# Retuning how many gathered expert rows are placed around the last dense softmax in the static work order

A Trainium2 kernel in raw Bass, reviewed for correctness before it was run.

## The reference

~~~python
import math
import jax, jax.numpy as jnp
from jax import lax
import numpy as np
D_MODEL = 1024
BATCH = 1
SEQ = 512
DEPTH = 1
CHUNK = 64
EPS = 1e-6
SSD_WIDTH = D_MODEL // 2
SSD_HEAD_DIM = 64
SSD_HEADS = SSD_WIDTH // SSD_HEAD_DIM
SSD_GROUPS = 2
SSD_HEADS_PER_GROUP = SSD_HEADS // SSD_GROUPS
SSD_STATE = 128
CONV_WIDTH = 4
SSD_CONV_CH = SSD_WIDTH + 2 * SSD_GROUPS * SSD_STATE
DIFF_WIDTH = D_MODEL - SSD_WIDTH
DIFF_HEADS = 4
DIFF_VDIM = DIFF_WIDTH // DIFF_HEADS
DIFF_QKDIM = DIFF_VDIM // 2
ROPE_DIM = DIFF_QKDIM // 4
ROPE_THETA = 500000.0
Q_BLOCK = 128
QK_COLS = DIFF_HEADS * 2 * DIFF_QKDIM
SPLITS = (SSD_WIDTH,
          SSD_WIDTH + SSD_CONV_CH,
          SSD_WIDTH + SSD_CONV_CH + SSD_HEADS,
          SSD_WIDTH + SSD_CONV_CH + SSD_HEADS + QK_COLS,
          SSD_WIDTH + SSD_CONV_CH + SSD_HEADS + 2 * QK_COLS)
IN_COLS = SPLITS[-1] + DIFF_WIDTH
MIX_WIDTH = SSD_WIDTH + DIFF_WIDTH
PEER_HEADS = 8
N_KEYS = 128
N_EXPERTS = N_KEYS * N_KEYS
PEER_KEY_DIM = 256
PEER_HALF = PEER_KEY_DIM // 2
PEER_TOPK = 16
PEER_TOKEN_BLOCK = 128
kernel_name = "hybrid_ssd_diffattn_peer_block"
def rmsnorm(x, w):
    xf = x.astype(jnp.float32)
    y = xf * lax.rsqrt(jnp.mean(xf * xf, axis=-1, keepdims=True) + EPS)
    return (y * w.astype(jnp.float32)).astype(x.dtype)
def rotary_tables(seq):
    inv = jnp.power(ROPE_THETA, -jnp.arange(0, ROPE_DIM, 2, dtype=jnp.float32) / ROPE_DIM)
    ang = jnp.arange(seq, dtype=jnp.float32)[:, None] * inv[None, :]
    return jnp.cos(ang), jnp.sin(ang)
def partial_rotary(x, cos, sin):
    half = ROPE_DIM // 2
    c = cos[:, None, None, :]
    s = sin[:, None, None, :]
    xf = x.astype(jnp.float32)
    x1, x2, xp = xf[..., :half], xf[..., half:ROPE_DIM], xf[..., ROPE_DIM:]
    out = jnp.concatenate([x1 * c - x2 * s, x1 * s + x2 * c, xp], axis=-1)
    return out.astype(x.dtype)
def causal_depthwise_conv(u, w, b):
    out = lax.conv_general_dilated(
        u, w[:, None, :].astype(u.dtype), window_strides=(1,),
        padding=[(CONV_WIDTH - 1, 0)],
        dimension_numbers=('NWC', 'WIO', 'NWC'),
        feature_group_count=u.shape[-1])
    return out + b.astype(u.dtype)
def ssd_branch(z, xbc, dt_raw, conv_w, conv_b, dt_bias, a_log, d_skip, norm_w):
    f32 = jnp.float32
    b, s, _ = z.shape
    nc = s // CHUNK
    G, HG = SSD_GROUPS, SSD_HEADS_PER_GROUP
    xbc = jax.nn.silu(causal_depthwise_conv(xbc, conv_w, conv_b))
    xs, bm, cm = jnp.split(xbc, [SSD_WIDTH, SSD_WIDTH + G * SSD_STATE], axis=-1)
    xs = xs.reshape(b, nc, CHUNK, G, HG, SSD_HEAD_DIM).astype(f32)
    bm = bm.reshape(b, nc, CHUNK, G, SSD_STATE).astype(f32)
    cm = cm.reshape(b, nc, CHUNK, G, SSD_STATE).astype(f32)
    dt = jax.nn.softplus(dt_raw.astype(f32) + dt_bias.astype(f32)).reshape(b, nc, CHUNK, G, HG)
    a = -jnp.exp(a_log.astype(f32)).reshape(G, HG)
    a_cs = jnp.cumsum(dt * a, axis=2)
    xdt = xs * dt[..., None]
    seg = a_cs[:, :, :, None] - a_cs[:, :, None, :]
    causal = jnp.tril(jnp.ones((CHUNK, CHUNK), dtype=bool))[:, :, None, None]
    decay = jnp.exp(jnp.where(causal, seg, -jnp.inf))
    cb = jnp.einsum('bclgn,bcsgn->bclsg', cm, bm)
    y_diag = jnp.einsum('bclsg,bclsgh,bcsghp->bclghp', cb, decay, xdt)
    decay_to_end = jnp.exp(a_cs[:, :, -1:] - a_cs)
    states = jnp.einsum('bclgn,bclgh,bclghp->bcghpn', bm, decay_to_end, xdt)
    chunk_decay = jnp.exp(a_cs[:, :, -1])
    def step(carry, inp):
        st, dc = inp
        return carry * dc[..., None, None] + st, carry
    init = jnp.zeros_like(states[:, 0])
    _, prev = lax.scan(step, init, (jnp.moveaxis(states, 1, 0), jnp.moveaxis(chunk_decay, 1, 0)))
    prev = jnp.moveaxis(prev, 0, 1)
    y_off = jnp.einsum('bclgn,bcghpn,bclgh->bclghp', cm, prev, jnp.exp(a_cs))
    y = y_diag + y_off + xs * d_skip.astype(f32).reshape(G, HG)[:, :, None]
    y = y.reshape(b, s, SSD_WIDTH)
    y = (y * jax.nn.silu(z.astype(f32))).reshape(b, s, G, SSD_WIDTH // G)
    y = y * lax.rsqrt(jnp.mean(y * y, axis=-1, keepdims=True) + EPS)
    y = y.reshape(b, s, SSD_WIDTH) * norm_w.astype(f32)
    return y.astype(z.dtype)
def diff_attention(q, k, v, qn_w, kn_w, lq1, lk1, lq2, lk2, subln_w, lambda_init, cos, sin):
    f32 = jnp.float32
    b, s, _ = q.shape
    nb = s // Q_BLOCK
    q = q.reshape(b, s, DIFF_HEADS, 2, DIFF_QKDIM)
    k = k.reshape(b, s, DIFF_HEADS, 2, DIFF_QKDIM)
    vf = v.reshape(b, s, DIFF_HEADS, DIFF_VDIM).astype(f32)
    q = partial_rotary(rmsnorm(q, qn_w), cos, sin).astype(f32)
    kf = partial_rotary(rmsnorm(k, kn_w), cos, sin).astype(f32)
    lam = (jnp.exp(jnp.sum(lq1.astype(f32) * lk1.astype(f32)))
           - jnp.exp(jnp.sum(lq2.astype(f32) * lk2.astype(f32))) + lambda_init)
    qb = jnp.moveaxis(q.reshape(b, nb, Q_BLOCK, DIFF_HEADS, 2, DIFF_QKDIM), 1, 0)
    k_chunk = jnp.arange(s) // CHUNK
    scale = DIFF_QKDIM ** -0.5
    def block(args):
        qi, i = args
        q_chunk = (i * Q_BLOCK + jnp.arange(Q_BLOCK)) // CHUNK
        mask = k_chunk[None, :] <= q_chunk[:, None]
        sc = jnp.einsum('bqhjd,bkhjd->bhjqk', qi, kf) * scale
        p = jax.nn.softmax(jnp.where(mask, sc, -jnp.inf), axis=-1)
        attn = p[:, :, 0] - lam * p[:, :, 1]
        return jnp.einsum('bhqk,bkhd->bqhd', attn, vf)
    o = lax.map(block, (qb, jnp.arange(nb)))
    o = jnp.moveaxis(o, 0, 1).reshape(b, s, DIFF_HEADS, DIFF_VDIM)
    o = rmsnorm(o, subln_w) * (1.0 - lambda_init)
    return o.reshape(b, s, DIFF_WIDTH).astype(v.dtype)
def peer_ffn(x, w_q, sub_keys, u, v):
    f32 = jnp.float32
    b, s, d = x.shape
    tb = PEER_TOKEN_BLOCK
    xt = x.reshape((b * s) // tb, tb, d)
    K = PEER_TOPK
    def block(xb):
        q = (xb @ w_q).reshape(tb, PEER_HEADS, 2, PEER_HALF).astype(f32)
        sc = jnp.einsum('thjd,hjnd->thjn', q, sub_keys.astype(f32))
        s_half, i_half = lax.top_k(sc, K)
        cand = (s_half[:, :, 0, :, None] + s_half[:, :, 1, None, :]).reshape(tb, PEER_HEADS, K * K)
        cand_idx = (i_half[:, :, 0, :, None] * N_KEYS + i_half[:, :, 1, None, :]).reshape(tb, PEER_HEADS, K * K)
        top_s, top_pos = lax.top_k(cand, K)
        idx = jnp.take_along_axis(cand_idx, top_pos, axis=-1)
        g = jax.nn.softmax(top_s, axis=-1)
        u_sel = u[idx]
        v_sel = v[idx]
        h = jax.nn.gelu(jnp.einsum('td,thkd->thk', xb, u_sel).astype(f32), approximate=False)
        return jnp.einsum('thk,thkd->td', (g * h).astype(xb.dtype), v_sel)
    out = lax.map(block, xt)
    return out.reshape(b, s, d).astype(x.dtype)
def setup_inputs(seed: int = 0) -> dict:
    key = jax.random.key(seed)
    ks = jax.random.split(key, 24)
    f32 = jnp.float32
    nrm = lambda k, shape, sc: jax.random.normal(k, shape, f32) * sc
    L = DEPTH
    dt0 = jnp.exp(jax.random.uniform(ks[5], (L, SSD_HEADS), f32) * (math.log(0.1) - math.log(0.001)) + math.log(0.001))
    return {
        'x': nrm(ks[0], (BATCH, SEQ, D_MODEL), 1.0),
        'mix_norm_w': 1.0 + nrm(ks[1], (L, D_MODEL), 0.05),
        'w_in': nrm(ks[2], (L, D_MODEL, IN_COLS), D_MODEL ** -0.5),
        'conv_w': nrm(ks[3], (L, CONV_WIDTH, SSD_CONV_CH), CONV_WIDTH ** -0.5),
        'conv_b': nrm(ks[4], (L, SSD_CONV_CH), 0.02),
        'dt_bias': dt0 + jnp.log(-jnp.expm1(-dt0)),
        'a_log': jnp.log(jax.random.uniform(ks[6], (L, SSD_HEADS), f32, 1.0, 16.0)),
        'd_skip': 1.0 + nrm(ks[7], (L, SSD_HEADS), 0.1),
        'ssd_norm_w': 1.0 + nrm(ks[8], (L, SSD_WIDTH), 0.05),
        'q_norm_w': 1.0 + nrm(ks[9], (L, DIFF_QKDIM), 0.05),
        'k_norm_w': 1.0 + nrm(ks[10], (L, DIFF_QKDIM), 0.05),
        'lambda_q1': nrm(ks[11], (L, DIFF_QKDIM), 0.1),
        'lambda_k1': nrm(ks[12], (L, DIFF_QKDIM), 0.1),
        'lambda_q2': nrm(ks[13], (L, DIFF_QKDIM), 0.1),
        'lambda_k2': nrm(ks[14], (L, DIFF_QKDIM), 0.1),
        'subln_w': 1.0 + nrm(ks[15], (L, DIFF_VDIM), 0.05),
        'w_out': nrm(ks[16], (L, MIX_WIDTH, D_MODEL), MIX_WIDTH ** -0.5),
        'ffn_norm_w': 1.0 + nrm(ks[17], (L, D_MODEL), 0.05),
        'peer_w_q': nrm(ks[18], (L, D_MODEL, PEER_HEADS * PEER_KEY_DIM), D_MODEL ** -0.5),
        'peer_sub_keys': nrm(ks[19], (L, PEER_HEADS, 2, N_KEYS, PEER_HALF), PEER_HALF ** -0.5),
        'peer_u': nrm(ks[20], (L, N_EXPERTS, D_MODEL), D_MODEL ** -0.5),
        'peer_v': nrm(ks[21], (L, N_EXPERTS, D_MODEL), 0.5),
    }
def reference(x, mix_norm_w, w_in, conv_w, conv_b, dt_bias, a_log, d_skip, ssd_norm_w,
              q_norm_w, k_norm_w, lambda_q1, lambda_k1, lambda_q2, lambda_k2, subln_w,
              w_out, ffn_norm_w, peer_w_q, peer_sub_keys, peer_u, peer_v):
    cos, sin = rotary_tables(x.shape[1])
    for layer in range(DEPTH):
        lambda_init = 0.8 - 0.6 * math.exp(-0.3 * layer)
        hn = rmsnorm(x, mix_norm_w[layer])
        proj = hn @ w_in[layer]
        z, xbc, dt_raw, q, k, v = jnp.split(proj, SPLITS, axis=-1)
        y_ssd = ssd_branch(z, xbc, dt_raw, conv_w[layer], conv_b[layer], dt_bias[layer],
                           a_log[layer], d_skip[layer], ssd_norm_w[layer])
        y_diff = diff_attention(q, k, v, q_norm_w[layer], k_norm_w[layer], lambda_q1[layer],
                                lambda_k1[layer], lambda_q2[layer], lambda_k2[layer],
                                subln_w[layer], lambda_init, cos, sin)
        x = x + jnp.concatenate([y_ssd, y_diff], axis=-1) @ w_out[layer]
        x = x + peer_ffn(rmsnorm(x, ffn_norm_w[layer]), peer_w_q[layer], peer_sub_keys[layer],
                         peer_u[layer], peer_v[layer])
    return x
_drawn_inputs = setup_inputs
def setup_inputs(seed=0):
    import zlib
    import numpy as np
    out = dict(_drawn_inputs(seed))
    spreads = {}
    factors = {}
    for name, (base, spread) in spreads.items():
        noise = np.random.default_rng([zlib.crc32(name.encode()), seed]).standard_normal(out[name].shape)
        drawn = base * np.exp(spread * noise) if base else spread * noise
        out[name] = __import__('jax').numpy.asarray(drawn.astype(out[name].dtype))
    for name, factor in factors.items():
        out[name] = (out[name] * factor).astype(out[name].dtype)
    return out
~~~

## The kernel before

This version passed the check below.

Parts that the change does not touch are left out, as marked.

~~~python
import math
import numpy as np
import concourse.bass as bass
from concourse import mybir
from contextlib import ExitStack
F32 = mybir.dt.float32
I32 = mybir.dt.int32
U32 = mybir.dt.uint32
BF16 = mybir.dt.bfloat16
ALU = mybir.AluOpType
ACT = mybir.ActivationFunctionType
AXX = mybir.AxisListType.X
P = 128
SEQ, DM = 512, 1024
NB = SEQ // P
KC = DM // P
HALF = 512
SSDW, HD, NH, NG, NST = 512, 64, 8, 2, 128
HPG = NH // NG
STRIP = 32
CONVW, CONVC = 4, 1024
CB = CONVC // P
DH, QKD, VD = 4, 64, 128
RD = 8
EPS = 1e-6
LAMBDA_INIT = 0.8 - 0.6 * math.exp(-0.3 * 0)
PH, TOPK, NKEY, NEXP = 8, 16, 128, 128 * 128
NSLOT = PH * TOPK
NEG = -3.0e38
NHALFW = 4
RING = 5
LAG = 44
MORE = 8
HB = NB // 2
HT = HB * P
UNIT = 2 * TOPK
NUNIT = HB * NSLOT // UNIT
NTOK = 4
NGRP = HT // NTOK
FIRSTJ = 64
EXTRA = P // PH
FEW = HT - EXTRA
FEWG = FEW // NTOK
LATE = 5
WARM = 12
ACT_FROM = 0, 0
COL_Z, COL_XBC, COL_DT, COL_Q, COL_K, COL_V = 0, 512, 1536, 1544, 2056, 2568
IN_TILES = (COL_XBC, COL_XBC + 512, COL_Z, COL_Q, COL_K, COL_V)
R_DTB, R_ALOG, R_D, R_QN, R_KN, R_L = 0, 8, 16, 24, 88, 152
NROW = R_L + 4 * 64
C_ID, C_IOTA, C_TRI, C_COS, C_SIN = 0, 128, 256, 384, 384 + NB * RD
NCONST = C_SIN + NB * RD
V_MIX, V_SSD, V_SUB, V_CW, V_CB = 0, 8, 12, 13, 13 + CB * CONVW
V_FIRST = V_CB + CB
V_FFN = V_FIRST + TOPK
V_SUM = V_FFN + KC
V_HEAD = V_SUM + NH
V_TOKEN = V_HEAD + PH
NCOLP = V_TOKEN + EXTRA
COVER = (0, 2, 16), (2, 4, 8), (4, 8, 4), (8, 16, 2)
NCAND = sum((end - first) * n for first, end, n in COVER)
FIRST_OF = [sum((min(a, end) - first) * n for first, end, n in COVER if first < a) for a in range(TOPK)]
def bc(ap, axis, n):
    a = ap.unsqueeze(axis)
    shape = list(a.shape)
    shape[axis] = n
    return a.broadcast_to(shape)
def row_stream():
    s = []
    for q in range(LATE * UNIT + LAG):
        n, k = q // UNIT, q % UNIT
        if n < LATE:
            s.append(("ru", q))
        if 0 < n <= LATE and k == LAG - UNIT - 4:
            s += [("e", n - 1), ("hg", n - 1)]
        if 0 < n <= LATE and k == LAG - UNIT:
            s.append(("w", n - 1))
        if q >= LAG:
            s.append(("rv", q - LAG))
        if n < LATE and k == UNIT - 1:
            s.append(("H", n))
    for n in range(LATE, NUNIT):
        s += [("ru", n * UNIT + k) for k in range(UNIT)] + [("e", n), ("H", n), ("hg", n), ("w", n)]
        s += [("rv", n * UNIT + k) for k in range(UNIT)]
    return s
def work_order():
    on = lambda names, b: [(n, b) for n in names.split()]
    many = lambda name, first, end: [(name, i) for i in range(first, end)]
    stream = row_stream()
    place = [0]
    def rows(m):
        out = []
        while place[0] < len(stream) and (m or stream[place[0]][0] not in ("ru", "rv")):
            item = stream[place[0]]
            m -= item[0] in ("ru", "rv")
            out.append(item)
            place[0] += 1
        return out
    extra_left = many("eu", 0, EXTRA)
    def extra(m):
        out = extra_left[:m]
        del extra_left[:m]
        return out
    o = many("x", 0, 4) + on("dt", 0) + many("x", 4, 5) + on("dt", 1) + many("cv", 0, 1) + many("x", 5, 6)
    o += many("cv", 1, 2) + many("x", 6, 7) + many("cv", 2, 4) + many("x", 7, 8) + on("acs", 0) + many("cv", 4, 8) + on("hl ea", 0)
    o += on("z", 0) + on("z", 1) + on("D S1 M", 0) + on("q", 0) + on("q", 1) + on("S2", 0) + on("k", 0) + on("S3", 0) + on("D", 1)
    o += on("S1 M", 1) + on("qs q1", 0) + on("k", 1) + on("S2", 1) + on("q2", 0) + on("ks k1", 0) + on("v", 0) + on("S3", 1)
    o += on("k2", 0) + on("v", 1) + many("qt", 0, 4)
    def attention(first, end, after, between):
        out = on("A", first) + on("A", first + 1) + between[:1] + on("c", first) + between[1:]
        for i in range(first, end):
            ended = [0] if i == DH else []
            out += on("B", i)
            for b in ended:
                out += on("N", b)
            if i + 2 < end:
                out += on("A", i + 2)
            if i + 1 < end:
                out += on("c", i + 1)
            for b in ended:
                out += on("n2", b)
            then = after.get(i, [])
            ahead = ended or i == 6
            out += then[:1] + on("C", i) if ahead else on("C", i)
            if (i + 1) % DH == 0:
                out += on("nq", i // DH)
            out += then[1:] if ahead else then
        return out
    def second_attention(first, end, after, between):
        out = on("m A", first) + on("m A", first + 1) + on("E", first) + between[:1] + on("c", first) + between[1:]
        for i in range(first, end):
            out += on("B", i)
            if first < i + 1 < end - 1:
                out += on("E", i + 1)
            if i + 1 < end:
                out += on("c", i + 1)
            if i + 2 < end:
                out += on("m A", i + 2)
            then = after.get(i, [])
            if i == 13:
                out += then[:1] + on("E", 15) + on("N", 2) + then[1:2] + on("n2", 2) + on("C", i) + then[2:]
            elif i > 13:
                out += then[:1] + on("C", i)
                out += on("nq", i // DH) if i == 15 else []
                out += then[1:]
            else:
                out += on("C", i)
                out += on("nq", i // DH) if i == 11 else []
                out += then
        return out
    after = {i: many("x", 9 + i, min(10 + i, 16)) for i in range(8)}
    after[4] += on("T", 0)
    after[7] += on("N n2", 1) + on("R0", 0) + on("T", 1) + many("cv", 8, 10) + on("R1 Q", 0) + many("cv", 10, 12)
    after[7] += on("R0", 1) + many("cv", 12, 14) + on("F", 0) + on("R1 Q", 1) + on("U", 0) + on("F", 1) + on("k", 2)
    after[7] += on("U", 1) + on("k", 3)
    o += attention(0, 8, after, on("x", 8))
    def pick(n):
        b, q = n // 4, n % 4
        h = b * PH + 2 * q
        return many("r", h, h + 2) + on("t", h) + on("y yc", n)
    o += many("cv", 14, 16) + many("W", 0, 4) + many("K", 0, 2) + on("ks k1", 1) + many("W", 4, 8) + many("K", 2, 4)
    o += pick(0) + on("z", 2) + on("D", 2) + on("k2", 1) + on("S1", 2) + on("z", 3) + many("qt", 4, 6) + rows(3) + on("M", 2) + rows(6)
    o += on("q", 2) + on("S2", 2) + on("q", 3) + on("S3", 2) + on("D", 3) + rows(4) + on("S1", 3) + rows(2) + on("M", 3) + on("qs q1", 1) + rows(1)
    o += on("v", 2) + on("q2", 1) + on("v", 3) + rows(2) + on("S2", 3) + many("qt", 6, 8) + on("S3", 3) + rows(1)
    at_start = many("W", 8, 9) + rows(2)
    first, second, sums, keys, columns = pick(1)
    between = {9: [first], 10: [second, sums], 11: [keys], 12: [columns] + rows(1)}
    after = {}
    for i in range(8, 16):
        after[i] = many("W", i + 1, min(i + 2, 16)) + (between[i] if i in between else rows({8: 3, 13: 1, 14: 3, 15: 0}[i]))
    after[15] = on("T", 2)
    after[15] += rows(2) + on("N n2", 3) + rows(2) + on("R0", 2) + on("T", 3) + rows(4) + on("R0", 3) + rows(5) + on("R1 Q", 2)
    after[15] += rows(4) + on("F", 2) + rows(1) + on("R1 Q", 3) + many("K", 4, 6) + on("F", 3) + on("U", 2) + many("K", 6, 8) + on("U", 3) + many("kc", 6, 8) + rows(7)
    o += second_attention(8, 16, after, at_start)
    o += many("W", 16, 20) + many("K", 8, 10) + pick(2) + rows(7) + many("W", 20, 24) + many("K", 10, 12)
    o += rows(12) + many("W", 24, 28) + many("K", 12, 14) + pick(3) + rows(9) + many("W", 28, 32) + on("gl", 0) + many("K", 14, 16)
    def cost(item):
        kind, n = item
        if kind == "yc":
            return 4.5 if n >= NUNIT else 2.5
        if kind == "y":
            return 2.5 if n >= NUNIT else 1.9
        return {"r": 3.0, "t": 3.2, "ru": 1.22, "rv": 1.25, "H": 0.2, "xi": 0.5, "w": 0.6, "ws": 1.0, "oh": 1.0}.get(kind, 0.0)
    work = []
    for n in (9, 11, 13, 15):
        h = 4 * (n // 2)
        for q, item in enumerate(many("r", h, h + 4)):
            work += [item] + rows(3)
            if (n, q) == (13, 1):
                work += on("ws", 2)
        work += on("t", h) + rows(2) + on("t", h + 2) + rows(2)
        work += on("y", n) + rows(2) + on("yc", n) + rows(1)
        if n in (11, 15):
            work += on("e", n)
    first, second, sums, keys, columns = pick(4)
    work += on("xi", 0) + rows(1) + [first] + on("xi", 1) + on("sel", 0) + rows(9) + on("oh", 0) + [second] + rows(3) + on("oh", 1) + [sums, keys, columns]
    work += rows(1) + on("ws", 3)
    spent, w = 0.0, 0
    for j in range(FIRSTJ):
        o += on("gl", j) if j else []
        o += on("ye", (j - 4) // 2) if j in (4, 6) else []
        while w < len(work) and spent < 3.36 * (j + 1):
            o.append(work[w])
            spent += cost(work[w])
            w += 1
    o += work[w:]
    o += on("ye", 2)
    g = 0
    for k, j in enumerate(range(FIRSTJ, NKEY)):
        if 0 < g < NGRP - 1:
            o += on("oh", g + 1)
        o += rows(1)
        if k >= 3:
            o += [("gm", n) for n in range(max(0, g - 3), g) if ("gm", n) not in o]
        o += on("gl", j) + on("og", g)
        o += on("eh", 2) if k == 57 else []
        g += 1
        if k == 2:
            o += on("sel", 1)
        o += on("gw", j - 1)
        o += rows(1 + (k % 4 == 0) - (k % 6 == 5))
        o += extra(1) if k % 3 == 0 and k >= 3 else []
        if k in (52, 54):
            o += on("eh", (k - 52) // 2)
    o += on("gm", NGRP - 1) + on("gw", NKEY - 1)
    first, second, sums, keys, columns = pick(LATE)
    o += rows(2) + [first] + rows(2) + [second] + rows(1) + [sums] + rows(1) + [keys] + rows(1) + [columns]
    for n in range(LATE + 1, NUNIT):
        first, second, sums, keys, columns = pick(n)
        o += rows(14) + [first] + rows(14) + [second] + rows(6) + [sums] + rows(6) + [keys] + rows(6) + [columns] + rows(18)
    o += rows(NSLOT * 2 * HB) + many("fin", 0, 2)
    return o
def block_program(nc, x, x_t, w_in, w_dt, w_out, w_q, keys_t, u, u_t, v, rows, ffn_w, cols, consts, out, away, x_kept):
    ctx = ExitStack()
    with ctx:
        def sb(name, shape, dt=F32):
            return ctx.enter_context(nc.sbuf_tensor(name, shape, dt))
        def sem(name):
            return ctx.enter_context(nc.semaphore(name))
        X = sb("X", [P, NB, DM])
        Y = sb("Y", [P, NB, DM])
        T8 = sb("T8", [P, 2, KC, HT])
        BIG = sb("BIG", [P, NKEY * HT])
        place = [0]
        first_of = {}
        def part(n, name=None):
            if name:
                first_of[name] = place[0]
            place[0] += n
            return BIG[:, place[0] - n:place[0]]
        W = part(NHALFW * 4 * HALF).rearrange("p (a n) -> p a n", a=NHALFW)
        XBC = part(CB * (HT + CONVW - 1), "XBC").rearrange("p (c n) -> p c n", c=CB)
        ROWS = part(NROW)
        ONES = part(P)
        TRIC = part(NCONST - 2 * P)
        Q2F = part(2 * PH * HT)
        Q2 = Q2F.rearrange("p (a n) -> p a n", n=HT)
        XC = Q2F[:, 0:CB * HT].rearrange("p (c n) -> p c n", c=CB)
        Z = Q2F[:, CB * HT:CB * HT + 2 * HALF].rearrange("p (b n) -> p b n", b=2)
        Q = Q2F[:, CB * HT + 2 * HALF:].rearrange("p (b n) -> p b n", b=2)
        K = part(2 * HALF, "K").rearrange("p (b n) -> p b n", b=2)
        QT = part(DH * HT, "QT").rearrange("p (h n) -> p h n", h=DH)
        DABF = part(DM)
        DAB = DABF.rearrange("p (h n) -> p h n", n=P)
        FW = DABF
        SEGF = part(DM, "SEG")
        SEG = SEGF.rearrange("p (g n) -> p g n", g=NG)
        AT = SEGF[:, 0:SEQ]
        DTT = SEGF[:, 0:SEQ]
        PPF = part(4 * HALF, "PP")
        PP = PPF.rearrange("p (a j n) -> p a j n", a=2, j=2)
        XS, XDT, XDTE = PPF[:, 0:SSDW], PPF[:, SSDW:2 * SSDW], PPF[:, 2 * SSDW:3 * SSDW]
        BM = PPF[:, 3 * SSDW:3 * SSDW + NG * NST]
        CBM = PPF[:, 3 * SSDW + NG * NST:].rearrange("p (g n) -> p g n", g=NG)
        ST = part(SSDW, "ST")
        TMP = part(2 * HALF).rearrange("p (a n) -> p a n", a=2)
        FREEJ = -(-place[0] // HT)
        place[0] = FREEJ * HT
        SCA0 = part(4 * HALF).rearrange("p (a n) -> p a n", a=4)
        V = part(NB * HALF, "V").rearrange("p (b n) -> p b n", b=NB)
        KT = part(DH * SEQ).rearrange("p (h n) -> p h n", h=DH)
        SCA1 = part(4 * HALF).rearrange("p (a n) -> p a n", a=4)
        SC = [SCA0, SCA1, V, KT]
        SCR = BIG[:, place[0]:]
        SCRJ = place[0] // HT
        HBUF = BIG[:, :].rearrange("p (j t) -> p j t", t=HT)
        ISELS = SCR[:, 1152:1664].rearrange("p (b j k) -> p b j k", b=HB, j=2)
        CONST = sb("CONST", [P, 2 * P])
        COLS = sb("COLS", [P, NCOLP])
        IDENT = CONST[:, C_ID:C_ID + P]
        IOTA = CONST[:, C_IOTA:C_IOTA + NKEY]
        TRI = TRIC[:, 0:P]
        COS, SIN = TRIC[:, P:P + NB * RD], TRIC[:, P + NB * RD:P + 2 * NB * RD]
        SS = sb("SS", [P, 8 * NB])
        DT = sb("DT", [P, NB, NH])
        DTS = sb("DTS", [P, 6, NB * NH])
        DA = sb("DA", [P, NB, NH])
        ACS = sb("ACS", [P, NB, 2 * NH])
        EACS = sb("EACS", [P, NB, NH])
        DTE = sb("DTE", [P, NB, NH])
        CD = sb("CD", [P, NB, NH])
        AH = sb("AH", [P, NH])
        OF_HEAD, OF_TOKEN = COLS[:, V_HEAD:V_HEAD + PH], COLS[:, V_TOKEN:V_TOKEN + EXTRA]
        EIDX = DA[:, :, :].rearrange("p b h -> p (b h)")[:, 0:TOPK].bitcast(I32)
        EIDXF = CD[:, :, :].rearrange("p b h -> p (b h)")[:, 0:TOPK]
        EH = DT[:, :, :].rearrange("p b h -> p (b h)")[:, 0:TOPK]
        EHM = DTS[:, 0:4, :].rearrange("p m n -> p (m n)").rearrange("p (h k) -> p h k", k=TOPK)
        EHT = ACS[:, :, :].rearrange("p b n -> p (b n)")[:, 0:EXTRA]
        UV = sb("UV", [P, RING, DM])
        SMALL = sb("SMALL", [P, 64])
        MX = sb("MX", [P, 2, 2])
        NMX = sb("NMX", [P, 2, 2])
        SUMS = sb("SUMS", [P, DH * NB, 2])
        RS = sb("RS", [P, 3, DH])
        NSQ = sb("NSQ", [P, NB, NG + DH])
        LAM = sb("LAM", [P, 6])
        LT = TMP[:, 0, 0:QKD]
        DIAG = TMP[:, 0, 0:2 * P].rearrange("p (b n) -> p b n", n=P)
        XW = Y[:, 0:2, :].rearrange("p b (c n) -> p (b c) n", n=HT)
        NORM0 = TMP[:, 1, 0:HT]
        SQT = Q2F[:, 0:KC * HT].rearrange("p (c n) -> p c n", n=HT)
        WC = sb("WC", [P, 8])
        G = sb("G", [P, NB, NSLOT])
        IDX = sb("IDX", [P, HB, NSLOT], I32)
        H = sb("H", [P, 2, UNIT])
        HG = sb("HG", [P, 2, UNIT])
        KT3 = sb("KT3", [P, 4, HT])
        EALL, EOWN, ETOK = KT3[:, 0, P:2 * P], KT3[:, 1, P:2 * P], KT3[:, 2, P:2 * P]
        SQ = KT3[:, :, :].rearrange("p (b a) n -> p b (a n)", b=2)
        SC_BACK = T8[:, 1].rearrange("p c n -> p (c n)").rearrange("p (a n) -> p a n", a=4)
        def pick_space(kind):
            nh = 4 if kind == 2 else 2
            m, place = (KT3[:, :, :].rearrange("p a n -> p (a n)") if kind == 1 else SCR[:, 0:1152]), [0]
            def part(n):
                place[0] += n
                return m[:, place[0] - n:place[0]]
            table = KT3[:, :, :].rearrange("p a n -> p (a n)") if kind == 2 else part(HALF)
            cand = table[:, HALF - nh * NCAND:HALF] if kind == 1 else part(nh * NCAND)
            return (table.bitcast(BF16), cand.rearrange("p (h c) -> p h c", c=NCAND),
                    part(2 * nh * TOPK).rearrange("p (h j k) -> p h j k", j=2, k=TOPK),
                    part(64 * (kind < 2)).rearrange("p (j k) -> p j k", j=2),
                    part(nh * TOPK).rearrange("p (h k) -> p h k", k=TOPK),
                    part(nh * TOPK).bitcast(U32).rearrange("p (h k) -> p h k", k=TOPK),
                    part(2 * nh * TOPK).bitcast(U32).rearrange("p (h m) -> p h m", m=2 * TOPK),
                    part(5 * nh * TOPK).bitcast(U32).rearrange("p (j k) -> p j k", j=5),
                    part(nh * TOPK).bitcast(BF16).rearrange("p (h m) -> p h m", m=2 * TOPK))
        KEYS_A = Q2F[:, 0:PH * NKEY].rearrange("p (a n) -> p a n", n=NKEY)
        KEYS = Y[:, HB:NB, :].rearrange("p b (a n) -> p (b a) n", n=NKEY)
        ONEHOT = X[:, HB:NB, :].rearrange("p q (a i k) -> p q a i k", a=2, i=NTOK)
        STREAM = [T8[:, 0, 0:4, :].rearrange("p c n -> p (c n)"), T8[:, 0, 4:8, :].rearrange("p c n -> p (c n)"),
                  Y[:, HB, :], Y[:, HB + 1, :]]
        NS = len(STREAM)
        def u_place(j):
            return X[:, j, :] if j in (2, 3) else STREAM[j % NS]
        BANKS = ctx.enter_context(nc.psum_tensor("BANKS", [P, 8, HALF], F32))
        PS = [BANKS[:, i, :] for i in range(8)]
        EY = HBUF[:, 0:FIRSTJ, FEW:HT]
        ld_x = [sem(f"ld_x{i}") for i in range(NB)]
        xw_done, sq_v, f_act = sem("xw_done"), sem("sq_v"), sem("f_act")
        ld_cols, diag_ready, scale_full = sem("ld_cols"), sem("diag_ready"), sem("scale_full")
        ld_t_lower, ld_t_upper, ld_t_second, w_first = (sem(n) for n in ("ld_t_lower", "ld_t_upper", "ld_t_second", "w_first"))
        ld_id, ld_par, ld_fw, ld_keys, ones_set = (sem(n) for n in ("ld_id", "ld_par", "ld_fw", "ld_keys", "ones_set"))
        w_full = [sem(f"w_full{i}") for i in range(NHALFW)]
        sq_done, rs_half, rs_done, y_ready, t_full, t_done = (sem(n) for n in (
            "sq_done", "rs_half", "rs_done", "y_ready", "t_full", "t_done"))
        proj_full, proj_free, fill_full, fill_done, conv_done, xc_done, halo_done = (sem(n) for n in (
            "proj_full", "proj_free", "fill_full", "fill_done", "conv_done", "xc_done", "halo_done"))
        dt_step, dt_act, da_ready = sem("dt_step"), sem("dt_act"), sem("da_ready")
        dab_ready, ssd_in, ssd_in_free, seg_full, seg_ready, seg_exp = (sem(n) for n in (
            "dab_ready", "ssd_in", "ssd_in_free", "seg_full", "seg_ready", "seg_exp"))
        m_ready, xdt_ready, y_full, yoff_full, st_full, y_free, st_ready, y_sq = (sem(n) for n in (
            "m_ready", "xdt_ready", "y_full", "yoff_full", "st_full", "y_free", "st_ready", "y_sq"))
        qk_ready, qk_sq = sem("qk_ready"), sem("qk_sq")
        ut_full, ut_done = sem("ut_full"), sem("ut_done")
        sc_full, mx_ready, exp_done, at_ready, att_full, att_done, pv_full, o_sq = (sem(n) for n in (
            "sc_full", "mx_ready", "exp_done", "at_ready", "att_full", "att_done", "pv_full", "o_sq"))
        yrs_half, yrs_done = sem("yrs_half"), sem("yrs_done")
        res_full, res_free = sem("res_full"), sem("res_free")
        q2_full, q2_done, ks_full, ks_done = (sem(n) for n in ("q2_full", "q2_done", "ks_full", "ks_done"))
        chosen, g_raw, g_exp, idx_ready = (sem(n) for n in ("chosen", "g_raw", "g_exp", "idx_ready"))
        ld_upper = sem("ld_upper")
        t_late, dense_keys, n_half, f_half = sem("t_late"), sem("dense_keys"), sem("n_half"), sem("f_half")
        used, h_ready, gelu_done = sem("used"), sem("h_ready"), sem("gelu_done")
        row_in = [sem(f"row_in{i}") for i in range(RING + MORE)]
        sel_ready, selt_full, selt_done = sem("sel_ready"), sem("selt_full"), sem("selt_done")
        oh_i, oh_abs, oh_ja, gb_full, gm_done, gc_done, gw_done = (sem(n) for n in (
            "oh_i", "oh_abs", "oh_ja", "gb_full", "gm_done", "gc_done", "gw_done"))
        u_in, v_in = [sem(f"u_in{i}") for i in range(NS)], [sem(f"v_in{i}") for i in range(NS)]
        hd_full, ge_done, vd_full, acc_full = sem("hd_full"), sem("ge_done"), sem("vd_full"), sem("acc_full")
        out_ready, stored, sc_away, sc_back = (sem(n) for n in ("out_ready", "stored", "sc_away", "sc_back"))
        x_away, x_back, masked = sem("x_away"), sem("x_back"), sem("masked")
        xi_in, xi_full, ex_ready, ye_full = (sem(n) for n in ("xi_in", "xi_full", "ex_ready", "ye_full"))
        ey_in, ey_out = sem("ey_in"), sem("ey_out")
        eh_gelu, eh_in, eh_full, eh_done = (sem(n) for n in ("eh_gelu", "eh_in", "eh_full", "eh_done"))
        dve_seq, lam_step, lam_act = sem("dve_seq"), sem("lam_step"), sem("lam_act")
        ORDER = work_order()
        nth = lambda names: {s: i for i, s in enumerate(s for s in ORDER if s[0] in names)}
        JOB = {s: n for s, n in nth(("x", "dt", "acs", "z", "q", "k", "v", "qt")).items()}
        fills = [s for s in JOB if s[0] == "x" and s[1] >= CB]
        JOB = {s: n for n, s in enumerate(s for s in JOB if s not in fills)}
        NORMS, TURNS, ROOTS = nth(("N", "F")), nth(("T",)), nth(("q1", "k1", "N"))
        SQUARES, RES = nth(("qs", "ks")), nth(("R0", "R1"))
        ROWSEQ = nth(("ru", "rv", "eu"))
# ... lines 404 to 411 left out
        WEIGHED = {j: n for n, j in enumerate(j for j in range(NKEY) if KW[j])}
        COPIED = {g: n for n, g in enumerate(g for g in range(NGRP) if JS[g] < NKEY)}
        kind_of = lambda n: 2 if n >= NUNIT else int(n >= LATE)
        CHOSEN = nth(("r",))
        EXPS = nth(("e",))
        DENSE = {t: m for m, t in enumerate(t for t in ORDER if t[0] == "y" and t[1] >= NUNIT)}
        RAW = {n: m for m, n in enumerate(n for step, n in ORDER if step == "y" and ("e", n) in EXPS)}
        EH_NEXT = next(i for step, i in ORDER[ORDER.index(("eh", 2)):] if step == "og")
        POS = {s: i for i, s in enumerate(ORDER)}
        rows_until = lambda step: sum(s[0] in ("ru", "rv", "eu") for s in ORDER[:POS[step]])
        FIRST_V = rows_until(("gm", NGRP - 1))
# ... lines 423 to 438 left out
        SPACES = spaces()
        LAST_IN = {}
# ... lines 441 to 462 left out
        PLACES = ring_places()
        CLOSED = {}
# ... lines 465 to 498 left out
        WDT = K[:, 0, 0:KC * STRIP]
# ... lines 500 to 1209 left out
        def _(dve):
# ... lines 1211 to 1388 left out
            def choose(b, h):
                n = b * (PH // 2) + h // 2
                _, _, TOPV, _, TOPS, _, TOPI, _, _ = pick_space(kind_of(n))
# ... lines 1392 to 1398 left out
            def choose_sums(b, h):
                n = b * (PH // 2) + h // 2
                _, CAND, TOPV, _, TOPS, POS, _, _, _ = pick_space(kind_of(n))
# ... lines 1402 to 1411 left out
            def choice_space(n):
                b, q = n // 4, n % 4
                TABLE, _, _, ISELU, TOPS, POS, TOPI, PAB, VAL = pick_space(kind_of(n))
# ... lines 1415 to 1486 left out
            for step, i in ORDER:
# ... lines 1488 to 1575 left out
                elif step == "yc":
                    columns_of_choice(i)
                elif step == "ws":
                    dve.wait_ge(g_exp, EXPS[("e", 4 * i + 3)] + 1)
                    softmax_of(G[:, i, :], PH, 8).then_inc(sel_ready, 1)
# ... lines 1581 to 1637 left out
        def _(pool):
            ROWS_IN_ORDER = list(ROWSEQ)
# ... lines 1640 to 1656 left out
def kernel(**inputs):
# ... lines 1658 to 1663 left out
    cols = np.concatenate([
# ... lines 1665 to 1667 left out
        vec("ffn_norm_w").reshape(KC, P).T, np.tile(np.eye(STRIP, NH, dtype=np.float32), (P // STRIP, 1)),
        np.tile(np.eye(PH, dtype=np.float32), (EXTRA, 1)), np.repeat(np.eye(EXTRA, dtype=np.float32), PH, axis=0)], axis=1)
# ... lines 1670 to 1692 left out
    args = [nc.dram_tensor(k, a.shape, F32, kind="ExternalInput").ap() for k, a in arrays.items()]
    args.append(nc.dram_tensor("out", (SEQ, DM), F32, kind="ExternalOutput").ap())
    args += [nc.dram_tensor(k, (P, n * HALF), F32, kind="Internal").ap() for k, n in (("away", 3), ("x_kept", 4))]
# ... lines 1696 to 1699 left out
~~~

## The change

The kernel runs from one static list, `ORDER`, in which gathered-row work is interleaved with the dense expert matmuls. The change puts five rows instead of one between the end of unit 4's choice and `("ws", 3)`, the softmax over the last dense token block. Four more gathered rows are then consumed before the second half of the key loop, which fills Vector-engine time there and leaves fewer rows for the tail. Row numbers, ring places and semaphore targets are derived from the list, so they are meant to follow.

~~~diff
--- before.py
+++ after.py
@@ -193,9 +193,9 @@
         if n in (11, 15):
             work += on("e", n)
     first, second, sums, keys, columns = pick(4)
     work += on("xi", 0) + rows(1) + [first] + on("xi", 1) + on("sel", 0) + rows(9) + on("oh", 0) + [second] + rows(3) + on("oh", 1) + [sums, keys, columns]
-    work += rows(1) + on("ws", 3)
+    work += rows(5) + on("ws", 3)
     spent, w = 0.0, 0
     for j in range(FIRSTJ):
         o += on("gl", j) if j else []
         o += on("ye", (j - 4) // 2) if j in (4, 6) else []
~~~

## The check

The check is the build for the chip, then a run in the instruction-level simulator with its race detector on. The run must end, and the outputs must be finite and agree with the reference within bounds. The ways it can end:

A. it passes
B. a data race: two accesses to the same memory (SBUF, PSUM or DRAM) that nothing orders, a PSUM bank conflict among them
C. a semaphore race: a wait that different increments can meet, or an increment or clear that is not ordered with a wait and can change what the wait sees
D. deadlock or hang: instructions wait on each other for ever, whether the build finds the cycle, the simulator stops, or the run times out
E. NaN or inf turns up in an output or on the way
F. wrong values: finite, but they differ from the reference by more than the check allows
G. a read of memory that was never written or still holds another tile's data, or an access out of bounds
H. the build refuses the kernel: no space, an operand or instruction that the hardware rules do not allow, or a check of the builder such as low-precision accumulation
I. the chip stops the program with an error

## The review, before the run

Only the interleaving changes. `rows(m)` takes the next `m` row items from one stream, plus any `e/H/hg/w` items that follow them. No row is added or dropped, and the accumulation order over `rv` is the same, so values should not move.

**Index production against gather.** This is the place where a small count change could hang the kernel. A `ru` of unit n must follow `("yc", n)` in `ORDER`.
- Before `work`, 9+7+3+2+1+7+13+12+28 = 82 rows are placed.
- The four dense picks take 19 each, which gives 158. Then 1+9+3 gives 171 at `("yc", 4)`.
- `ru` q sits at stream index 2q−44 for q from 44 to 159. Unit 4 therefore starts at index 212, after 171.
- The edited call ends at 176 instead of 172.
- The 64 trips of the second loop take 64+64+16−10 = 134 rows, reaching 310 instead of 306.
- `pick(LATE)` places 2+2+1+1+1 rows before its `columns`, so `("yc", 5)` comes after 317 rows instead of 313.
- The first stream segment holds 160+160 = 320 rows, so `ru` 160 is row 320 and still comes after `("yc", 5)`. The margin falls from 7 to 3 but holds.
- `("yc", 6)` is at 363 against 384, and `("yc", 7)` is at 427 against 448.

**Items dragged along by the stream.**
- `("w", 2)` follows stream index 172. It used to come after `("ws", 3)`; now it comes before it.
- Both are Vector softmaxes, over different blocks of `G`: block 0 for unit 2, and `G[:, 3, :]` for `ws`.
- `("e", 2)` and `("hg", 2)` follow index 164, already inside `rows(9)`, so what `w` 2 needs is still earlier.
- `("e", 15)` is unmoved, and `dve.wait_ge(g_exp, EXPS[("e", 4 * i + 3)] + 1)` looks its target up.
- Both `ws` steps keep their order, so `sel_ready` counts are unchanged. `("sel", 1)` is still later, at `k == 2`.

**Second loop.**
- `e 4` and `hg 4` are reached at count 284. They were placed just before `("eh", 0)` at `k == 52`; now they come at `k == 51`.
- `w 4`, at count 288, moves from `k == 55` to just before `("eh", 0)`.
- `eh` works on `EH`, `EHM` and `EHT`, carved from `DT`, `DTS` and `ACS`. The unit path uses `H`, `HG` and `G`. No overlap is visible.
- The `eu` rows are keyed to `k`; the sixteenth is still at `k == 48`, before `("eh", 0)`.

**Tail units.** `e 5` follows index 351. The stretch between `sums` and `keys` of unit 6 covers 351 to 356 now, and 347 to 352 before, so it stays in the same gap. Unit 7's gap covers 415 to 420 and contains index 415, after which `e 6` falls.

**`H`/`HG` halves.** Reuse is fixed by the stream's internal order, with `hg n` well after the last `rv` of unit n−2. The edit does not touch that order.

**Placement by cost.** Work already overran the budget: about 232 against 3.36·64 = 215. The edited part was already in `o += work[w:]`, after `("gl", 63)`. No earlier item moves against a `gl`.

**Ring slots.** `ROWSEQ`, `FIRST_V`, `POS` and `rows_until` come from `ORDER`. Pool takes `list(ROWSEQ)`, so its gather order matches the Vector engine's consumption order. Places that close when `gl` overwrites `BIG` should follow as well.

**Least trust.** The bodies of `ring_places()` and `CLOSED` are not shown. They decide which borrowed places rows use while dense data advances. A hard-coded row number or assertion there could break after a shift of four. Every visible derived quantity is computed, which argues against it.

**Numerics, shapes and uninitialised reads.** No operand, dtype or address expression changes.

Chances: A 0.82, B 0.05, C 0.01, D 0.05, E 0.01, F 0.02, G 0.01, H 0.03, I 0.00.

Forecast: A

## The result

The version passed the check. It also gave the right result on a Trainium2 chip.

## An earlier try

An earlier version of this change deadlocked:

~~~text
DeadlockException: Deadlock detected!
simulate(): machine quiescent with 28 timeline(s) still parked — deadlock:
  core 0 I-11686: parked on SemWait { wait: SyncWait { sync_type: semaphore, id: 176, ant_name: Some("idx_ready"), wait_mode: sem_ge_imm, wait_value: Some(6), wait_reg: None }, receive_overhead_ns: 8 }
  core 0 I-12472: parked on SemWait { wait: SyncWait { sync_type: semaphore, id: 97, ant_name: Some("barrier_Pool_Activation_PE_DVE_SP_release"), wait_mode: sem_ge_imm, wait_value: Some(1), wait_reg: None }, receive_overhead_ns: 12 }
  core 0 I-12521: parked on DeviceAcquire { device: Engine { engine: Activation, component: WAIT_STAGE }, role: OTHER, parts: DeviceParts { mask: 65535, mode: 0 } }
  core 0 I-12522: parked on DeviceAcquire { device: Engine { engine: Activation, component: WAIT_STAGE }, role: OTHER, parts: DeviceParts { mask: 65535, mode: 0 } }
  core 0 I-12523: parked on DeviceAcquire { device: Engine { engine: Activation, component: WAIT_STAGE }, role: OTHER, parts: DeviceParts { mask: 65535, mode: 0 } }
[cut]
~~~

From that version to this one:

~~~diff
--- before.py
+++ after.py
@@ -188,19 +188,19 @@
             work += [item] + rows(3)
             if (n, q) == (13, 1):
                 work += on("ws", 2)
         work += on("t", h) + rows(2) + on("t", h + 2) + rows(2)
         work += on("y", n) + rows(2) + on("yc", n) + rows(1)
         if n in (11, 15):
             work += on("e", n)
     first, second, sums, keys, columns = pick(4)
     work += on("xi", 0) + rows(1) + [first] + on("xi", 1) + on("sel", 0) + rows(9) + on("oh", 0) + [second] + rows(3) + on("oh", 1) + [sums, keys, columns]
-    work += rows(1) + on("ws", 3)
+    work += rows(5) + on("ws", 3)
     spent, w = 0.0, 0
     for j in range(FIRSTJ):
         o += on("gl", j) if j else []
         o += on("ye", (j - 4) // 2) if j in (4, 6) else []
         while w < len(work) and spent < 3.36 * (j + 1):
             o.append(work[w])
             spent += cost(work[w])
             w += 1
     o += work[w:]
@@ -212,19 +212,19 @@
         o += rows(1)
         if k >= 3:
             o += [("gm", n) for n in range(max(0, g - 3), g) if ("gm", n) not in o]
         o += on("gl", j) + on("og", g)
         o += on("eh", 2) if k == 57 else []
         g += 1
         if k == 2:
             o += on("sel", 1)
         o += on("gw", j - 1)
-        o += rows(1 + (k % 4 == 0))
+        o += rows(1 + (k % 4 == 0) - (k % 6 == 5))
         o += extra(1) if k % 3 == 0 and k >= 3 else []
         if k in (52, 54):
             o += on("eh", (k - 52) // 2)
     o += on("gm", NGRP - 1) + on("gw", NKEY - 1)
     first, second, sums, keys, columns = pick(LATE)
     o += rows(2) + [first] + rows(2) + [second] + rows(1) + [sums] + rows(1) + [keys] + rows(1) + [columns]
     for n in range(LATE + 1, NUNIT):
         first, second, sums, keys, columns = pick(n)
         o += rows(14) + [first] + rows(14) + [second] + rows(6) + [sums] + rows(6) + [keys] + rows(6) + [columns] + rows(18)
~~~

## Why

The risk is an order, not a value. A gathered row `("ru", q)` needs the index that the choice of its unit writes, and the last step of that choice is `("yc", n)`. `rows(m)` hands out stream rows by count without looking at units, so the place of `yc` among the rows must be counted.

**Where unit 5 begins.** `LATE` is 5 and `UNIT` is 32. The first part of `row_stream()` therefore holds 160 `ru` and 160 `rv`, which are rows 0 to 319. Row 320 is `("ru", 160)`, the first of unit 5. At most 320 rows may stand before `("yc", 5)`.

**The count here.**
- 82 rows precede `work`, and the four dense choices take 19 each, giving 158.
- 1 + 9 + 3 rows give 171, and `rows(5)` gives 176.
- The 64 trips of the second loop take 64 + 64 + 16 − 10 = 134 rows, giving 310. The 16 comes from `k % 4 == 0` and the 10 from `k % 6 == 5`.
- `rows(2) + [first] + rows(2) + [second] + rows(1) + [sums] + rows(1) + [keys] + rows(1) + [columns]` puts seven more before `columns`, giving 317.

Row 320 follows with three rows to spare. The version before stood at 313.

**What the earlier try decides.** It had `rows(1) + on("ws", 3)` and `o += rows(1 + (k % 4 == 0))`. The same count gives 172 + 144 = 316 after the loop and 323 before `columns`, so `ru` 160, 161 and 162 stood before `("yc", 5)`. In code order, `first`, two rows, `second` and then row 320 came before `sums`, `keys` and `columns`.

The tool reports a wait on `idx_ready` with `wait_value: Some(6)`, which fits the sixth unit, unit 5. The circle is then as follows. The Vector engine, running `for step, i in ORDER`, stands at `ru` 160 and waits for its row. The gather of that row waits for `idx_ready` to reach 6. The increment belongs to `("yc", 5)`, which lies later in the Vector engine's own list. The wait lines are left out and the log line names no engine, so placing the `idx_ready` wait on Pool is a reading of `ROWS_IN_ORDER = list(ROWSEQ)`. The body of `columns_of_choice` is left out too, so the increment at `("yc", 5)` is inferred.

**What leaves room for the edit.** The term `- (k % 6 == 5)` withholds ten rows in the loop, and the edit spends four of them. `rows(8)` would put the count at exactly 320, and `rows(9)` would put `ru` 160 before its index. Neither was run.

**Other units.** `("yc", 4)` stands at 171 rows, and unit 4 begins at row 212. `("yc", 6)` stands at 363 against 384, and `("yc", 7)` at 427 against 448.

**Dragged items.** `("w", 2)` follows row 172, so it now comes before `("ws", 3)` instead of after it. By the review's reading these are softmaxes over different parts of `G`. The `ws` wait takes its target from `EXPS[("e", 4 * i + 3)] + 1`, and `("e", 15)` did not move. `("sel", 1)` still comes later, at `k == 2`.

**Not settled.** The bodies of `ring_places()` and of most of the Vector engine's steps are left out. That ring places and the other semaphore targets follow the shift of four rests on the pass, not on lines that can be read. Nothing shown says whether the edit made the kernel faster.

## On a chip

The run on a Trainium2 chip also gave the right result, so the question is answered for that run. A simulator pass alone leaves open the real timing of the row gathers. Separately, the Trainium skill's page "DMA: Bandwidth & Descriptors" says that a semaphore shared by two DMAs in flight can be met by the later one's early increments, and asks for one semaphore per slot in flight; a wait that different increments can meet is outcome C of the check. The code declares `row_in` as one semaphore for each of `RING + MORE` places, but the lines that wait on them are left out.

## The review in hindsight

The forecast was right, and the step that decided it was the count: "`ru` 160 is row 320 and still comes after `("yc", 5)`. The margin falls from 7 to 3 but holds." The earlier try supports the view that this is the order that breaks. The same arithmetic gives 323 for that version, and its log shows a wait for `idx_ready` to reach 6. The review also placed `("w", 2)` correctly, now ahead of `("ws", 3)`, and checked units 6 and 7.

One omission is real. Naming `ring_places()` and `CLOSED` under "Least trust" was fair, since the lines that fill them are not shown. The review counted the −10 from `- (k % 6 == 5)` but did not say that the margin exists only because of that term: without it the count is 327.

## What to carry to other kernels

When work is dealt from one static list by counts, find each item that needs a result made by another item of the same list, and count how many items stand before its producer. A change of a few items in one place can move every later count, so check each later producer. Write the margin down as a number. Here 317 against a limit of 320 passed, and 323 left the machine waiting for `idx_ready` to reach 6, the value that fits the unit that the count names.
